# A change to a kernel

A Trainium2 kernel in raw Bass. Each change is traced through the code before it is run; then its result is given, and at the end why.

## The inputs

From the reference program:

~~~python
D_MODEL = 1024
BATCH = 1
SEQ = 512
DEPTH = 1
CHUNK = 64
MIX_WIDTH = D_MODEL
ATTN_WIDTH = MIX_WIDTH // 2
N_HEADS = 8
HEAD_DIM = ATTN_WIDTH // N_HEADS
POOL_WIDTH = MIX_WIDTH - ATTN_WIDTH
POOL_WINDOWS = (2, 4, 8, 16)
N_POOL_GROUPS = len(POOL_WINDOWS)
POOL_GROUP = POOL_WIDTH // N_POOL_GROUPS
IN_WIDTH = 3 * ATTN_WIDTH + N_HEADS + POOL_WIDTH
D_FF = -(-(8 * D_MODEL) // (3 * 256)) * 256
Q_BLOCK = 128
EPS = 1e-6
DEPTH_2 = 2
ROPE_THETA = 500000.0
NORM_EPS = 1e-6
N_MIXERS = 2
DA_HEADS = 8
DA_HEAD_DIM = D_MODEL // (2 * DA_HEADS)
DA_ROT = DA_HEAD_DIM // 4
MLA_HEADS = 16
MLA_Q_RANK = 384
MLA_KV_RANK = 256
MLA_NOPE = 64
MLA_ROPE = 32
MLA_V = 64
FFN_HIDDEN = 2816
CONV_WIDTH = 3
N_DA_LAYERS = (DEPTH_2 + N_MIXERS - 1) // N_MIXERS
N_MLA_LAYERS = DEPTH_2 // N_MIXERS
_drawn_inputs = setup_inputs
def setup_inputs(seed=0):
    out = dict(first_inputs(seed))
    for name, value in second_inputs(seed + 1).items():
        if name != "x":
            out[name + "_2"] = value
    return out
def setup_inputs(seed=0):
    import zlib
    import numpy as np
    out = dict(_drawn_inputs(seed))
    spreads = {}
    factors = {'attn_norm_g_2': 4.182,
     'ffn_norm_g_2': 6.633,
     'da_lam_q1_2': 8.0,
     'da_subln_g_2': 7.915,
     'mla_q_norm_g_2': 21.463,
     'mla_kv_norm_g_2': 23.728,
     'ffn_conv_b_2': 6.418,
     'final_norm_g_2': 32.286}
    for name, (base, spread) in spreads.items():
        noise = np.random.default_rng([zlib.crc32(name.encode()), seed]).standard_normal(out[name].shape)
        drawn = base * np.exp(spread * noise) if base else spread * noise
        out[name] = __import__('jax').numpy.asarray(drawn.astype(out[name].dtype))
    for name, factor in factors.items():
        out[name] = (out[name] * factor).astype(out[name].dtype)
    return out
~~~

## The kernel

This version passes the check below. Parts that the changes do not touch are left out, as marked.

~~~python
from contextlib import ExitStack
import concourse.bass as bass
from concourse import mybir
P = 128
S = 512
D = 1024
SLOT = 1024
FW = 528
EPS = 1e-6
PARTS = (range(0, 4), range(4, 8), range(8, 11))
BIG = float(2.0 ** 100)
F32 = mybir.dt.float32
F32R = mybir.dt.float32r
ALU = mybir.AluOpType
ACT = mybir.ActivationFunctionType
AX = mybir.AxisListType
C_ID, C_MA, C_MC, C_IH, C_ONE = 0, 128, 256, 384, 576
C_SEL = 704
C_GATE = 708
C_CDA, C_SDA = 714, 746
C_CML, C_SML = 778, 842
C_WF = 906
C_MQ, C_MK = 970, 986
C_END = 1002
V_N1, V_N2, V_FG, V_AN, V_FN, V_PS, V_QN, V_KN, V_SL, V_CV = 0, 8, 16, 24, 40, 56, 60, 63, 65, 66
V_END = 66 + 352
LN_EXP = "natural_log_exp_and_others"
NT, NFS, NB, NRAW, NSP = 34, 9, 8, 2, 3
STN = 8
WAIT = "wait"
SIGNALS = {
    "load": {}, "tri_load": {}, "bf_load": {}, "lam_load": {}, "fin_load": {}, "out_store": {},
    "whi": {"act": 1}, "wlo": {"dve": 1}, "hi": {"act": 1}, "lo": {"dve": 1},
    "gemm_f": {"pe": 1}, "gemm_t": {"pe": 1}, "mix": {"pe": 1}, "add": {"dve": 1},
    "warm": {"pe": 1}, "x_turn": {"pe": 1}, "x_copy_a": {"act": 1}, "x_copy_v": {"dve": 1},
    "vec": {"pe": 1, "act": 1}, "cvec": {"pe": 1, "act": 1}, "consts": {"act": 1}, "blank": {"pool": 1},
    "square": {"act": 1}, "acc": {"pool": 1}, "sums": {"pe": 1}, "root_in": {"dve": 1}, "root_ez": {"dve": 1}, "root_exp": {"act": 2}, "root_out": {"dve": 4},
    "eighth": {"dve": 1}, "both_in": {"dve": 2}, "both_out": {"dve": 2},
    "diag": {"dve": 1}, "over": {"pe": 1}, "over_copy": {"act": 1},
    "tok_qk": {"act": 1}, "tok_q": {"act": 1}, "tok_k": {"act": 1}, "tok_lat": {"act": 1}, "tok_f": {"act": 1},
    "rope": {"pool": 3}, "heads": {"pe": 1},
    "key_row": {"act": 1}, "score": {"pe": 1}, "pair": {"pe": 1}, "max": {"dve": 1}, "exp": {"act": 1},
    "p_one": {"dve": 2}, "p_two": {"dve": 3}, "z_sq": {"dve": 1}, "turn": {"pe": 1}, "value": {"pe": 1},
    "o_sq": {"act": 1}, "o_copy": {"act": 1}, "o_scale": {"dve": 1},
    "gate_in": {"dve": 2}, "gate_exp": {"act": 2}, "gate_log": {"dve": 2}, "gate_zero": {"pool": 1}, "gate_sum": {"pe": 1},
    "gate_rows": {"dve": 2},
    "scaled": {"dve": 1}, "silu": {"act": 1}, "tap2": {"act": 1}, "tap1": {"dve": 1}, "tap0": {"dve": 1},
    "prod": {"dve": 1}, "u_zero": {"pool": 1}, "window": {"pool": 1}, "ramp": {"pool": 1}, "less": {"dve": 1},
    "fg_cols": {"dve": 1}, "settle": {"dve": 1}, "lam_in": {"dve": 1}, "lam_exp": {"act": 1}, "lam": {"dve": 3},
    "lat_sq": {"act": 1}, "kv_mean": {"dve": 1}, "q_root": {"dve": 1}, "kpe_copy": {}, "mask_key": {"pool": 1}, "mask_query": {"pool": 1},
    "out_turn": {"pe": 1}, "out_copy": {"act": 1}, "out_add": {"dve": 1}, "out_sq": {"act": 1}, "out_in": {"dve": 1},
    "out_gain": {"dve": 1}, "out_root": {"act": 1}, "out_scale": {"dve": 1},
}
class Step:
    def __init__(self, kind, fields):
        self.kind = kind
        for name, value in fields.items():
            object.__setattr__(self, name, value)
class Group:
    done = turned = False
    gated = True
    heads = 8
class Slot:
    def __init__(self, i):
        self.i, self.free, self.ready = i, [], []
class Ring:
    def __init__(self, n):
        self.fr = [Slot(i) for i in range(n)]
    def get(self):
        s = self.fr.pop(0)
        s.ready = []
        return s
    def put(self, s, *done):
        s.free = list(done)
        self.fr.append(s)
class Engine:
    def __init__(self, e):
        self.e, self.past = e, {}
    def wait_ge(self, sem, count):
        if self.past.get(id(sem), 0) < count:
            self.past[id(sem)] = count
            self.e.wait_ge(sem, count)
def counts(items):
    out = []
    for x in items:
        if isinstance(x, list):
            out += counts(x)
        elif x is not None:
            out.append(x)
    return out
LAG = {"pe": 100.0, "act": 40.0, "dve": 40.0, "pool": 120.0}
HIDDEN = {"pe": 0.0, "act": 85.0, "dve": 80.0, "pool": 0.0}
PATIENCE = {"pe": 100.0, "act": 60.0, "dve": 60.0, "pool": 0.0}
def width_of(ap):
    n = 1
    for x in ap.shape[1:]:
        n *= x
    return n
def takes(kind, eng, f):
    def mm(n):
        return max(110.0, n / 2.26)
    def act(n, cols=0):
        return 170.0 + 93.0 * cols + 0.83 * n
    def dve(n):
        return 150.0 + 1.04 * n
# ... lines 106 to 125 left out
    if eng == "act":
        if kind in ("hi", "square"):
# ... lines 128 to 134 left out
        return {"tap2": 805.0, "silu": 625.0, "tok_qk": 890.0, "tok_q": 584.0, "tok_k": 482.0, "o_copy": 683.0,
                "key_row": 710.0, "root_exp": 450.0, "lat_sq": 660.0, "consts": 510.0, "vec": 220.0, "cvec": 470.0, "tok_f": 270.0,
                "gate_exp": 500.0, "lam_exp": 210.0}.get(kind, 600.0)
    if eng == "dve":
# ... lines 139 to 149 left out
        return {"add": 682.0, "tap1": 743.0, "tap0": 743.0, "settle": 745.0, "diag": 880.0, "root_in": 165.0, "root_ez": 165.0,
                "root_out": 760.0, "both_in": 370.0, "both_out": 370.0, "eighth": 170.0, "lam_in": 500.0, "lam": 500.0,
                "gate_in": 400.0, "gate_log": 560.0, "gate_rows": 1450.0, "out_in": 160.0, "z_sq": 160.0, "kv_mean": 170.0, "q_root": 170.0, "fg_cols": 160.0}.get(kind, 690.0)
    if kind == "rope":
        return 5000.0 if width_of(f["v1"]) == 256 else 2100.0
    return {"acc": 1675.0, "window": 1250.0, "ramp": 220.0}.get(kind, 120.0)
def build(nc, a, out):
    with ExitStack() as ctx:
        def sb(name, shape, dt):
            return ctx.enter_context(nc.sbuf_tensor(name, shape, dt))
        def sem(name):
            return ctx.enter_context(nc.semaphore(name))
        XT = sb("XT", [P, 8, S], F32)
        RAW = sb("RAW", [P, NRAW, SLOT], F32)
        WH = sb("WH", [P, NSP, SLOT], F32R)
        WL = sb("WL", [P, NSP, SLOT], F32R)
        R = sb("R", [P, NT, S], F32R)
        KT = sb("KT", [P, 16, S], F32R)
        PT = sb("PT", [P, 2, 20 * P], F32R)
        FS = sb("FS", [P, NFS, FW], F32)
        TOK = sb("TOK", [P, 4, 676], F32)
        RC = sb("RC", [P, 448], F32R)
        CN = sb("CN", [P, C_END], F32)
        VEC = sb("VEC", [P, V_END], F32)
        SM = sb("SM", [P, 672], F32)
        BK = [ctx.enter_context(nc.psum_tensor(f"bk{i}", [P, S], F32)) for i in range(NB)]
        on = {f"{kind}_{eng}": sem(f"{kind}_{eng}") for kind, engs in SIGNALS.items() for eng in engs}
        s_raw = [sem(f"s_raw{i}") for i in range(NRAW)]
        s_x = [sem(f"s_x{i}") for i in range(4)]
        s_id, s_n1, s_cv, s_cn, s_st, s_tri, s_lm, s_c, s_fin = (sem(n) for n in (
            "s_id", "s_n1", "s_cv", "s_cn", "s_st", "s_tri", "s_lm", "s_c", "s_fin"))
        s_out = [sem(f"s_out{i}") for i in range(8)]
        s_kpe = [sem(f"s_kpe{i}") for i in range(2)]
        IDN, ONES = CN[:, C_ID:C_ID + P], CN[:, C_ONE:C_ONE + P]
        MASK_C, MASK_H, UPPER, LOWER = RC[:, 0:P], RC[:, P:2 * P], RC[:, 320:448], RC[:, 256:384]
        def col(c):
            return VEC[:, c:c + 1]
        steps, made, newest = [], {}, {}
        def emit(kind, **fields):
            for eng, n in SIGNALS[kind].items():
                name = f"{kind}_{eng}"
                fields[eng + "0"] = made.get(name, 0)
                made[name] = fields[eng + "0"] + n
                newest[eng] = fields[eng] = (on[name], made[name])
            steps.append(Step(kind, fields))
            return steps[-1]
        strands, ready_at, free_at, tiled = [], {}, dict.fromkeys(LAG, 0.0), [False]
        def at_time(done):
            return ready_at.get((id(done[0]), done[1]), 0.0)
        def begins(eng, after):
            return max([free_at[eng]] + [at_time(d) + LAG[eng] for d in after])
        def emit(kind, **fields):
            t = None
            for eng, n in SIGNALS[kind].items():
                name = f"{kind}_{eng}"
                fields[eng + "0"] = made.get(name, 0)
                made[name] = fields[eng + "0"] + n
                newest[eng] = fields[eng] = (on[name], made[name])
                if n:
                    t = max(t or 0.0, begins(eng, fields.get("after", ())))
                    t += takes(kind, eng, fields)
                    if eng == "pe" and (kind == "pair") != tiled[0]:
                        t += 195.0
                        tiled[0] = kind == "pair"
                    ready_at[id(on[name]), made[name]] = t
                    free_at[eng] = t - HIDDEN[eng]
            st = Step(kind, fields)
            steps.append(st)
            return st
        def step(kind, **fields):
            return kind, fields
        class Strand:
            def __init__(self, gen, rank):
                self.gen, self.rank, self.next, self.over = gen, rank, None, False
            def go(self, st=None):
                try:
                    self.next = self.gen.send(st)
                except StopIteration:
                    self.next, self.over = None, True
        serial, hot = [0], []
        def spawn(gen, rank=1):
            serial[0] += 1
            strands.append(Strand(gen, (rank, serial[0])))
            return strands[-1]
        def run():
            while strands:
# ... lines 236 to 259 left out
                kind, fields = s.next
                s.go(emit(kind, **fields))
                if s.over:
                    strands.remove(s)
# ... lines 264 to 266 left out
        def bank(use="one"):
            while not banks.fr or taken[use] >= cap[use]:
                yield None
            taken[use] += 1
            b = banks.get()
            b.use = use
            return b
        def put_bank(b, *done):
            taken[b.use] -= 1
            banks.put(b, *done)
        def fslot():
            while not fsl.fr:
                yield None
            return fsl.get()
        smc = [0]
        def small(n):
            smc[0] += n
            return SM[:, smc[0] - n:smc[0]]
        class Pair:
            h = l = ready = None
        def fill(pair, n=0):
            while len(tiles.fr) < 2 + n:
                yield None
            pair.h, pair.l = tiles.get(), tiles.get()
            return pair
        queue = []
        def ticket():
            t = Group()
            queue.append(t)
            return t
        def fill_by(t, pairs):
            while queue[0] is not t:
                yield None
            for p in pairs:
                yield from fill(p, cap["kept"])
            queue.pop(0)
        def drop(pair, *done):
            tiles.put(pair.h, *done)
            tiles.put(pair.l, *done)
        def halves(dst_h, dst_l, src, after, scale=None, free=(), from_x=False):
            hi = yield step("hi", dst=dst_h, src=src, scale=1.0 if scale is None else scale, after=counts([*after, *free]))
            lo = yield step("lo", dst=dst_l, src=src, high=dst_h, scale=scale, from_x=from_x, after=[hi.act])
            return lo.dve
        def split_pair(pair, src, after, scale=None, rows=slice(0, P), from_x=False):
            h, l = pair.h, pair.l
            lo = yield from halves(R[rows, h.i, :], R[rows, l.i, :], src, after, scale, h.free + l.free, from_x)
            pair.ready = [lo]
            return lo
        chunks = []
        def chunk(nk, width, *pieces):
            chunks.append((nk, width, pieces))
        def wap(w, r0, nk, c0, cw):
            return w[r0:r0 + nk * P, c0:c0 + cw].rearrange("(t p) c -> p t c", p=P)
# ... lines 320 to 324 left out
        def plan_qk(w, g, qo, ko, nks=(2, 2, 2, 2)):
            k = 0
            for n in nks:
                chunk(n, 512, (0, wap(w, k * P, n, qo + g * 256, 256)), (256, wap(w, k * P, n, ko + g * 256, 256)))
                k += n
        def plan_v(w, g, vo, extra):
            if extra:
                for k, n in ((0, 3), (3, 3), (6, 2)):
                    chunk(n, 264, (0, wap(w, k * P, n, vo + g * 256, 256)), (256, wap(w, k * P, n, extra, 8)))
            else:
                for k in (0, 4):
                    chunk(4, 256, (0, wap(w, k * P, 4, vo + g * 256, 256)))
        def plan_rows(w, r0, nk, cs=(0, 512)):
            for c in cs:
                for k in range(0, nk, 2):
                    chunk(2, 512, (0, wap(w, r0 + k * P, 2, c, 512)))
        def plan_last_rows(w, r0):
            for k in (0, 1):
                chunk(1, 1024, (0, wap(w, r0 + k * P, 1, 0, 1024)))
        def plan_ffn(part, pieces, down, kept=False):
            for fb in PARTS[part]:
                for k in range(0, 8, 2):
                    chunk(2, 512, *[(256 * n, wap(w, k * P, 2, o + 256 * fb, 256)) for n, (w, o) in enumerate(pieces)])
            if kept:
                for k in range(0, 2 * len(PARTS[part]), 2):
                    for c in (0, 512):
                        chunk(2, 512, (0, wap(down, PARTS[part][0] * 256 + k * P, 2, c, 512)))
            else:
                plan_rows(down, PARTS[part][0] * 256, 2 * len(PARTS[part]))
# ... lines 354 to 390 left out
        def home(n):
            m, j = chunks[n][0] * chunks[n][1], n - kept
            if j < 0:
                return WH[:, n % NSP, 0:m], WL[:, n % NSP, 0:m]
            pairs = [KT[:, 2 * q:2 * q + 2, :].rearrange("p a c -> p (a c)") for q in range(8)]
            pairs += [PT[:, x, y * SLOT:y * SLOT + SLOT] for x in (0, 1) for y in (0, 1)]
            return pairs[j], pairs[len(PARTS[-1]) * 2 + j]
# ... lines 398 to 402 left out
        def coming(n, t):
            nk, width, _ = chunks[n]
            wires[0] = max(wires[0], t) + nk * width * P * 4 / 190.0
            ready_at[id(s_raw[n % NRAW]), landed[n]] = wires[0] + 2500.0
        def high_weights(which):
            for n in which:
                while NSP <= n < kept and n - NSP not in w_used or n >= NRAW and n not in lands or n >= kept and not Ms[3].valued:
                    yield None
                free = [] if n < NSP else [w_used[n - NSP]] if n < kept else counts([kfree, ptfree])
                w_split[n] = yield step("whi", n=n, m=chunks[n][0] * chunks[n][1], after=[(s_raw[n % NRAW], landed[n]), *free])
        def low_weights(which):
            for n in which:
                while n not in w_split:
                    yield None
                st = w_split[n]
                lo = w_low[n] = yield step("wlo", n=n, m=chunks[n][0] * chunks[n][1], after=[st.act])
                if n + NRAW < len(chunks):
                    emit("load", n=n + NRAW, of=lo)
                    lands[n + NRAW] = True
                    coming(n + NRAW, at_time(lo.dve))
        def weights():
            n = at[0]
            at[0] += 1
            while n not in w_low:
                yield None
            return n, chunks[n][0], w_low[n].dve
        def newest_use():
            return w_used[at[0] - 1]
# ... lines 431 to 464 left out
        def root(x, n, inv_d, after):
            v = small(n)
            st = yield step("root_in", x=x, v=v, inv_d=inv_d, after=counts(after))
            return (yield from root_of(v, n, st.dve))
        def root_of(v, n, done):
            l, y, c, o = (small(n) for _ in range(4))
            st = yield step("root_exp", v=v, l=l, y=y, after=[done])
            st = yield step("root_out", v=v, l=l, y=y, c=c, o=o, after=[st.act])
            return o, st.dve
# ... lines 474 to 476 left out
            def __init__(self, g=0, split=True, cols=None, sq_cols=None, bc=True, inv_d=1.0 / D, scaled=False):
                self.inv_d, self.bcast, self.scaled = inv_d, bc, scaled
                self.cols, self.sq_cols, self.g, self.split = cols, sq_cols, g, split
                self.sums = [None, None]
                self.whole = [0, 0]
                self.X = [Pair() for _ in range(8)] if split else []
                spawn(self.total(), 0)
            def feed(self, f, made=False):
                if self.split and not made:
                    spawn(self.make(f))
                spawn(self.square(f, 0), 2)
                if self.sq_cols is not None:
                    spawn(self.square(f, 1), 2)
            def make(self, f):
                yield from fill(self.X[f])
                sc = self.cols[:, f:f + 1] if self.cols is not None else col(self.g + f)
                yield from split_pair(self.X[f], XT[:, f, :], x_done[f], sc, from_x=True)
# ... lines 494 to 551 left out
            def use(self):
                self.uses += 1
                while self.spread is None:
                    yield None
            def used(self, done):
                self.uses -= 1
                if self.shut and not self.uses:
                    fsl.put(self.b, done)
            def free_x(self, *done):
                for pair in self.X:
                    drop(pair, *done)
        x_done = [[] for _ in range(8)]
        def add_x(nxt=None):
            def ev(m, bk, done):
                st = yield step("add", m=m, bank=bk.i, after=counts([done, x_done[m]]))
                x_done[m] = [st.dve]
                put_bank(bk, st.dve)
                if nxt:
                    nxt.feed(m)
            return ev
        def residual(O, nk, nxt=None):
            for c in (0, 1):
                yield from gemm_f(O, nk, 4, add_x(nxt), m0=4 * c)
            for pair in O:
                drop(pair, newest_use())
# ... lines 577 to 597 left out
        def landing(s, t):
            ready_at[id(s), 16] = t
            return (s, 16)
# ... lines 601 to 604 left out
        kfree = [[] for _ in range(16)]
# ... lines 606 to 613 left out
        ready_at[id(s_raw[0]), landed[0]], ready_at[id(s_raw[1]), landed[1]] = 5700.0, 6400.0
        wires[0] = 9000.0
        N = Norm(g=V_N1, scaled=True)
        flags = Group()
        flags.consts = flags.vec = flags.conv = False
        def warm():
            b = yield from bank("gemm")
            ready_at[id(blanked[0]), blanked[1]] = 1250.0
            while not made.get("gemm_t_pe", 0):
                st = yield step("warm", bank=b.i, i=blank.i, after=[blanked])
            tiles.put(blank, st.pe)
            put_bank(b, st.pe)
# ... lines 626 to 640 left out
        def x_copy(f, b, cut):
            st = yield step("x_copy_a" if f % 2 else "x_copy_v", f=f, bank=b.i, after=[cut])
            x_done[f] = [st.act if f % 2 else st.dve]
            put_bank(b, *x_done[f])
            cap["one"] = 4
            N.feed(f, made=True)
        def vectors(lo, hi):
            b = yield from bank()
            st = yield step("vec", bank=b.i, src=FS[0:hi, stg[0].i, 0:P], lo=lo, hi=hi, after=counts([b.free, (s_n1 if lo == 0 else s_st, 16 if lo == 0 else 128)]))
            put_bank(b, st.act)
            flags.vec = True
        def constants():
            while any(x.ready is None for x in N.X):
                yield None
            yield from vectors(V_N2, 66)
            fsl.put(stg[0], newest["act"])
            yield step("consts", after=[(s_cn, 16)])
            flags.consts = True
            b = yield from bank()
            st = yield step("cvec", bank=b.i, src=FS[0:88, stg[1].i, 0:4 * P], after=counts(b.free))
            put_bank(b, st.act)
            fsl.put(stg[1], st.act)
            flags.conv = True
# ... lines 664 to 673 left out
        ST = small(STN * 8)
        kset = [0]
        def turn_heads(c0, width, n, after, ups, put):
            b = yield from bank()
            st = yield step("heads", bank=b.i, c0=c0 + n * width, width=width, after=counts([b.free, after]))
            ups.append(st.pe)
            done = yield from put(n, BK[b.i], st.pe)
            put_bank(b, *done)
        def q_tiles(rows, Q):
            def put(n, bank, done):
                lo = yield from split_pair(Q[n], bank[0:rows, :], [done], rows=slice(0, rows))
                return [lo]
            return put
        def k_pair(base):
            def put(n, bank, done):
                i = base + 4 * n
                lo = yield from halves(KT[:, i, :], KT[:, i + 1, :], bank[:, :], [done], None, [kfree[i + x] for x in range(4)])
                kready[i] = [lo]
                return [lo]
            return put
        def k_tiles64(base):
            def put(n, bank, done):
                i = base + 2 * n
                while i not in lat.k:
                    yield None
                lo = yield from halves(KT[0:64, i, :], KT[0:64, i + 1, :], bank[0:64, :], [done], None, kfree[i] + kfree[i + 1])
                kready[i] = [lo, lat.k[i]]
                return [lo]
            return put
        def paired(groups, kind, lag, bundles):
# ... lines 704 to 710 left out
            def key_rows(n):
                G, h = pairs[n]
                while n * len(bundles) > state.scored + 1 or not (flags.consts and G.gated) or not tiles.fr:
                    yield None
                ck = tiles.get()
                st = yield step("key_row", dst=R[:, ck.i, :], src=G.ck, pair=G.p0 + h, after=counts([ck.free, G.ck_done]))
                ck.ready = [st.act]
                G.ckh[h] = ck
            def bundle(m):
# ... lines 720 to 746 left out
                for i in blocks:
                    L = state.units[4 * n + i] = Group()
# ... lines 749 to 784 left out
            def softmax_one(n, i, c):
                u, nk = 4 * n + i, (i + 1) * P
                while u not in state.units or state.units[u].p_done[c] is None:
                    yield None
                L, o = state.units[u], u % STN * 8 + c
                st = yield step("p_one", z=ST[:, o + 2:o + 3], rz=ST[:, o + 4:o + 5], p=FS[:, L.p[c].i, 0:nk], after=[L.p_done[c]])
                yield from turn_p(2 * u + c, 2 * n + c, i, L.p[c], st.dve)
# ... lines 792 to 844 left out
        def half_out(G, pair, odd, b, done):
            rows = slice(64 * odd, 64 * odd + 64)
            lo = yield from halves(R[rows, pair.h.i, :], R[rows, pair.l.i, :], BK[b.i][rows, :], [done], None, pair.h.free + pair.l.free)
            put_bank(b, lo)
            pair.half.append(lo)
            if len(pair.half) == 2:
                pair.ready = pair.half
            G.undone -= 1
            G.done = G.undone == 0
# ... lines 854 to 951 left out
        def new_group(G, nq):
            G.kbase = 8 * (kset[0] % 2)
            kset[0] += 1
            G.Q, G.V, G.O = [Pair() for _ in range(nq)], [Pair(), Pair()], [Pair(), Pair()]
            G.vready, G.vr, G.toks, G.cut, G.ups, G.split, G.valued = None, [], [], [], [], 0, False
            for p in G.O:
                p.half = []
        def in_line(*lists):
            for pairs in lists:
                t = ticket()
                spawn(fill_by(t, pairs), 0)
        def qkv_group(G, g, N, kind, spent, prior=None, before=None):
            new_group(G, 2)
            in_line(G.Q, G.V, G.O)
            def ev_qk(t, bk, done):
                free = tok_free if prior is None else prior.ups
                while N.rooted is None or len(free) < 4:
                    yield None
                st = yield step("tok_qk", t=t, bank=bk.i, rq=N.r8[:, t:t + 1], rk=N.r[:, t:t + 1],
                                after=counts([done, free, N.rooted]))
                G.toks.append(st.act)
                put_bank(bk, st.act)
# ... lines 974 to 989 left out
            def turn_q(n):
                while G.Q[n].h is None:
                    yield None
                yield from turn_heads(0, P, n, G.cut, G.ups, q_tiles(P, G.Q))
                G.split += 1
                G.turned = G.split == 4
            def turn_k(n):
                while before and not before.valued:
                    yield None
                yield from turn_heads(256, P, n, G.cut, G.ups, k_pair(G.kbase))
                G.split += 1
                G.turned = G.split == 4
# ... lines 1002 to 1004 left out
            def ev_v(t, bk, done):
                while N.rooted is None:
                    yield None
                res = []
                if extra:
                    st = yield step("tok_f", dst=G.flog[:, t * 8:t * 8 + 8], src=BK[bk.i][:, 256:264], r=N.r[:, t:t + 1],
                                    after=counts([done, N.rooted]))
                    res.append(st.act)
                    G.tflog.append(st.act)
                lo = yield from evict_v(G, t, BK[bk.i][:, 0:256], done, N.r, False)
                put_bank(bk, lo, *res)
# ... lines 1016 to 1023 left out
        FG = Group()
        def gates():
# ... lines 1026 to 1039 left out
            st = yield step("gate_exp", e1=e1, after=[st.dve])
            st = yield step("gate_log", dst=FS[:, lx.i, 0:S], z=z, e1=e1, after=[st.act, zero.pool])
            b = yield from bank()
            st = yield step("gate_sum", bank=b.i, lf=FS[:, lx.i, 0:S], tri=FS[:, tri.i, 0:S], after=counts([b.free, st.dve, (s_tri, 16)]))
# ... lines 1044 to 1061 left out
        def gates_over():
            yield from till(A1)
            fsl.put(FG.ckf, newest["act"])
            tiles.put(FG.cq, newest["pe"])
        PO, MX = [Pair() for _ in range(4)], [Pair() for _ in range(4)]
        pool_done = [0]
        def ev_pool(N):
            def ev(m, bk, done):
# ... lines 1070 to 1078 left out
                bufs = [(yield from fslot()), (yield from fslot())]
                now, sh, after = u, 1, counts([st.dve, zero.pool, bufs[0].free, bufs[1].free])
                for n in range(m + 1):
                    nx, lo = bufs[n % 2], 2 * sh - 1
                    st = yield step("window", dst=FS[:, nx.i, lo:FW], x=FS[:, now.i, lo:FW], y=FS[:, now.i, lo - sh:FW - sh],
                                    after=after)
                    now, sh, after = nx, 2 * sh, [st.pool]
                sums = FS[:, now.i, 16:FW]
                while not flags.consts:
                    yield None
                st = yield step("ramp", x=FS[:, now.i, 16:32], c=C_WF + 16 * m, after=after)
                st = yield step("less", dst=FS[:, u.i, 16:FW], s=sums, w=w, after=[st.pool])
                for f in bufs:
                    fsl.put(f, st.dve)
# ... lines 1093 to 1097 left out
        def mix():
            n, nk, split = yield from weights()
            for m in range(4):
                b = yield from bank("gemm")
                while PO[m].ready is None:
                    yield None
                st = yield step("mix", n=n, m=m, bank=b.i, x=(PO[m].h.i, PO[m].l.i), after=counts([split, PO[m].ready, b.free]))
                if m == 3:
                    w_used[n] = st.pe
                drop(PO[m], st.pe)
                spawn(mixed(m, b, st.pe))
        def mixed(m, b, done):
            yield from fill(MX[m])
            lo = yield from split_pair(MX[m], BK[b.i][:, :], [done], col(V_PS + m))
            put_bank(b, lo)
        def till(G):
            while not G.done:
                yield None
# ... lines 1116 to 1145 left out
        def value_plain(fb, keep, N, pairs):
            def ev(m, bk, done):
                yield from N.use()
                s = yield from fslot()
                st = yield step("scaled", dst=FS[:, s.i, 0:S], bank=bk.i, bc=N.bc, after=counts([done, N.spread, s.free]))
                N.used(st.dve)
                put_bank(bk, st.dve)
                yield from glu(m, keep, s, st.dve, pairs[m % 2])
            return ev
# ... lines 1155 to 1174 left out
        def settle(N):
            while N.spread is None or min(N.whole) < 8:
                yield None
            for f in range(8):
                st = yield step("settle", f=f, bc=N.bc, after=counts([N.spread, N.squared, x_done[f]]))
                x_done[f] = [st.dve]
            fsl.put(N.b, st.dve)
        def lam_sums():
            s = yield from fslot()
            emit("lam_load", i=s.i, after=counts(s.free))
            ready_at[id(s_lm), 64] = free_at["dve"] + 4000.0
            ls, subg = small(4), small(1)
            st = yield step("lam_in", i=s.i, ls=ls, after=[(s_lm, 64)])
            fsl.put(s, st.dve)
            st = yield step("lam_exp", ls=ls, after=[st.dve])
            st = yield step("lam", ls=ls, subg=subg, after=[st.act])
            for G in Gs:
                G.nlam, G.subg = ls[:, 3:4], subg
        lat = Group()
        lat.k, lat.ups, lat.toks = {}, [], []
        lat.rooted = None
        CX = [Pair() for _ in range(5)]
        Ms = [Group() for _ in range(4)]
        def ev_lat(NM, c0, width):
            def ev(t, bk, done):
                while NM.rooted is None or len(Gs[3].ups) < 4:
                    yield None
                st = yield step("tok_lat", t=t, c0=c0, width=width, bank=bk.i, r=NM.r[:, t:t + 1],
                                after=counts([done, Gs[3].ups, NM.rooted]))
                lat.toks.append(st.act)
                put_bank(bk, st.act)
            return ev
        def turn_lat(f):
            n = 4 if f < 3 else 8
            while len(lat.toks) < n:
                yield None
            yield from fill(CX[f])
            b = yield from bank()
            st = yield step("heads", bank=b.i, c0=f * P, width=P, after=counts([b.free, lat.toks[n - 4:n]]))
            lat.ups.append(st.pe)
            lo = yield from split_pair(CX[f], BK[b.i][:, :], [st.pe], col(V_QN + f))
            put_bank(b, lo)
        def sq_lat(ssq, c0, width, o):
            n = 4 if c0 == 0 else 8
            while len(lat.toks) < n:
                yield None
            jk = yield from fslot()
            free = counts([jk.free, lat.toks[n - 4:n]])
            for t in range(4):
                st = yield step("lat_sq", dst=FS[:, jk.i, 0:width], src=TOK[:, t, c0:c0 + width], z=ssq[:, o + t:o + t + 1],
                                after=free)
                free = [st.act]
            fsl.put(jk, st.act)
            return st.act
        def latents():
            ssq, rqs = small(8), small(4)
            yield from sq_lat(ssq, 0, 384, 0)
            lat.squared = yield from sq_lat(ssq, 384, 256, 4)
            st = yield step("kv_mean", x=ssq[:, 4:8], after=[lat.squared])
            r, rooted = yield from root(ssq[:, 0:8], 8, 1.0 / 384, [st.dve])
            lat.rkv, lat.rqs = r[:, 4:8], rqs
            st = yield step("q_root", dst=rqs, src=r[:, 0:4], after=[rooted])
            lat.rooted = st.dve
        def kpe():
            while len(lat.toks) < 8:
                yield None
            masked = yield step("mask_key", after=[])
            cs, sn = (CN[:, o:o + 64].rearrange("p (t c) -> p t c", c=16) for o in (C_CML, C_SML))
            s = yield from fslot()
            t1, t2 = (FS[:, s.i, o:o + 64].rearrange("p (t c) -> p t c", c=16) for o in (0, 64))
            st = yield step("rope", v1=TOK[:, :, 640:656], v2=TOK[:, :, 656:672], cs=cs, sn=sn, t1=t1, t2=t2,
                            after=counts([s.free, lat.toks]))
            fsl.put(s, st.pool)
            b = yield from bank()
            st = yield step("heads", bank=b.i, c0=576, width=100, after=counts([b.free, masked.pool, st.pool, lat.toks]))
            lat.ups.append(st.pe)
            lo = yield from halves(KT[64:100, 0, :], KT[64:100, 1, :], BK[b.i][64:100, :], [st.pe], None, kfree[0] + kfree[1])
            lat.k[0] = lo
            put_bank(b, lo)
            for n, (i0, i1) in enumerate(((2, 8), (8, 16))):
                emit("kpe_copy", n=n, i0=i0, i1=i1, after=counts([lo, kfree[i0:i1]]))
                ready_at[id(s_kpe[n]), 16] = at_time(lo) + 4500.0 + 2000.0 * n
                for i in range(i0, i1, 2):
                    lat.k[i] = (s_kpe[n], 16)
        def mla_group(G, g, prior, before):
            new_group(G, 4)
            G.heads, G.turned = 0, True
            G.tq, G.tk, G.qups, G.kups, G.rope = [], [], [], [], None
            in_line(G.V, G.O, *[[q] for q in G.Q])
            def free(part):
                while lat.rooted is None or len(lat.ups) < 6 or prior and len(prior.qups if part == "q" else prior.kups) < 4:
                    yield None
                return [lat.ups, lat.squared] if prior is None else prior.qups if part == "q" else prior.kups
            def ev_q(t, bk, done):
                after = yield from free("q")
                st = yield step("tok_q", t=t, bank=bk.i, r=lat.rqs[:, t:t + 1], after=counts([done, after, lat.rooted]))
                G.tq.append(st.act)
                put_bank(bk, st.act)
            def ev_kv(t, bk, done):
                bv = BK[bk.i][:, :].rearrange("p (h c) -> p h c", c=128)
                after = yield from free("k")
                st = yield step("tok_k", t=t, src=bv[:, :, 0:64], r=lat.rkv[:, t:t + 1], after=counts([done, after, lat.rooted]))
                G.tk.append(st.act)
                lo = yield from evict_v(G, t, bv[:, :, 64:128], done, lat.rkv, True)
                put_bank(bk, st.act, lo)
            def turn_in():
                while len(G.tq) < 4:
                    yield None
                if g == 0:
                    while len(lat.ups) < 6:
                        yield None
                    st = yield step("mask_query", after=[*lat.ups, lat.squared])
                    lat.masked = st.pool
                v = TOK[:, :, 0:400].rearrange("p t (h c) -> p t h c", c=100)
                cs, sn = (CN[:, o:o + 64].rearrange("p (t c) -> p t c", c=16).unsqueeze(2).to_broadcast([P, 4, 4, 16])
                          for o in (C_CML, C_SML))
                s = yield from fslot()
                t1, t2 = (FS[:, s.i, o:o + 256].rearrange("p (t h c) -> p t h c", t=4, c=16) for o in (0, 256))
                st = yield step("rope", v1=v[:, :, :, 64:80], v2=v[:, :, :, 80:96], cs=cs, sn=sn, t1=t1, t2=t2,
                                after=counts([s.free, G.tq]))
                fsl.put(s, st.pool)
                G.rope = [st.pool, lat.masked]
            def turn_k(n):
                while len(G.tk) < 4 or before and not before.valued or len(G.kups) < n:
                    yield None
                kready[G.kbase + 2 * n] = None
                yield from turn_heads(400, 64, n, G.tk, G.kups, k_tiles64(G.kbase))
            def turn_q(n):
                while G.rope is None or G.Q[n].h is None or len(G.qups) < n or len(G.kups) < n + 1:
                    yield None
                yield from turn_heads(0, 100, n, G.rope, G.qups, q_tiles(100, G.Q))
                while kready[G.kbase + 2 * n] is None or G.heads < n:
                    yield None
                G.heads += 1
# ... lines 1309 to 1321 left out
        def products():
# ... lines 1323 to 1345 left out
            def da_norm():
                last.n = Norm(cols=fgg, sq_cols=VEC[:, V_FG:V_FG + 8])
                return last.n
            yield from ffn(N2, value_plain, da_norm)
            ND = last.n
# ... lines 1351 to 1364 left out
            def mla_norm():
                last.n = Norm(g=V_AN + 8, bc=False)
                return last.n
            yield from ffn(N3, value_conv(0), mla_norm)
            NM = last.n
# ... lines 1370 to 1389 left out
        def way_out(O):
            gb = [(yield from fslot()), (yield from fslot())]
            emit("fin_load", at=[gb[0].i, gb[1].i], after=counts([gb[0].free, gb[1].free]))
            ready_at[id(s_fin), 32] = free_at["pe"] + 4000.0
            ws, xt = [], {}
            for ts in ((0, 1), (2,), (3,)):
# ... lines 1396 to 1419 left out
        def x_back(t, c, x):
            x.slot = x.ready = None
            x.free, x.dst = counts([Ms[3].qups, Ms[3].kups]), TOK[:, t, 0:S]
            if c:
                x.slot = yield from fslot()
                x.free, x.dst = x.slot.free, FS[:, x.slot.i, 0:S]
            b = yield from bank()
            st = yield step("out_turn", t=t, c=c, bank=b.i, after=counts([b.free, *x_done[4 * c:4 * c + 4]]))
            st = yield step("out_copy", dst=x.dst, bank=b.i, after=counts([st.pe, x.free]))
            put_bank(b, st.act)
            x.ready = st.act
        def block_out(t, bs, xs, gb):
            z, w, v = small(2), small(1), small(1)
            for c, (b, x) in enumerate(zip(bs, xs)):
                while x.ready is None:
                    yield None
# ... lines 1436 to 1443 left out
            st = yield step("out_scale", dst=xs[1].dst, r=r, g=FS[:, gb[1].i, 0:S], after=[rooted, (s_fin, 32)])
            emit("out_store", t=t, c=1, src=xs[1].dst, after=[st.dve])
            fsl.put(xs[1].slot, (s_out[2 * t + 1], 16))
            st = yield step("out_root", dst=xs[0].dst, r=r, after=[gained.dve, rooted])
            emit("out_store", t=t, c=0, src=xs[0].dst, after=[st.act])
        spawn(products(), 3)
        run()
        assert at[0] == len(chunks)
        def sync_program(e):
            w = Engine(e)
            def load(n):
                nk, width, pieces = chunks[n]
                dst = RAW[:, n % NRAW, 0:nk * width].rearrange("p (t c) -> p t c", c=width)
                for o, src in pieces:
                    e.dma_start(dst[:, :, o:o + src.shape[2]], src).then_inc(s_raw[n % NRAW], 16)
            x = a["x"][0]
            xq = x.rearrange("(t p) c -> p t c", p=P)
# ... lines 1461 to 1464 left out
            e.dma_start(TOK[:, :, 256:512], xq[:, :, 256:512]).then_inc(s_x[1], 16)
            e.dma_start(second[:, :, 0:256], xq[:, :, 512:768]).then_inc(s_x[2], 16)
            e.dma_start(second[:, :, 256:512], xq[:, :, 768:1024]).then_inc(s_x[3], 16)
            r0 = 0
            for name in ("norm1_g", "norm2_g", "final_g", "attn_norm_g_2", "ffn_norm_g_2", "pool_scale", "mla_q_norm_g_2",
                         "mla_kv_norm_g_2", "da_subln_g_2"):
                v = a[name].rearrange("(t p) -> t p", p=P) if name == "final_g" else a[name].rearrange("l (t p) -> (l t) p", p=P)
                if r0:
                    e.dma_start(FS[r0:r0 + v.shape[0], stg[0].i, 0:P], v).then_inc(s_st, 16)
                r0 += v.shape[0]
            e.dma_start(CN[:, P:C_END], a["cst"][:, P:C_END]).then_inc(s_cn, 16)
            cw, cb = a["ffn_conv_w_2"], a["ffn_conv_b_2"]
            for l in (0, 1):
                for half in (0, 1):
                    dst = FS[:, stg[1].i, (2 * l + half) * P:(2 * l + half + 1) * P]
                    for n, src in enumerate((cw[l, 2 * half], cw[l, 1] if half == 0 else cb[l])):
                        e.dma_start(dst[44 * n:44 * n + 44, :], src.rearrange("(t p) -> t p", p=P)).then_inc(s_cv, 16)
            for st in steps:
                if st.kind == "load":
                    w.wait_ge(*st.of.dve)
                    load(st.n)
                elif st.kind == "tri_load":
                    for done in st.after:
                        w.wait_ge(*done)
                    e.dma_start(st.dst, a["tri"]).then_inc(s_tri, 16)
                elif st.kind == "bf_load":
                    e.dma_start(st.dst, a["b_forget"][0].partition_broadcast(P)).then_inc(s_c, 16)
                elif st.kind == "kpe_copy":
                    for done in st.after:
                        w.wait_ge(*done)
                    dst = KT[64:100, st.i0:st.i1, :].bitcast(F32).rearrange("p (n x) c -> p n x c", x=2)
                    src = KT[64:100, 0:2, :].bitcast(F32).unsqueeze(1).to_broadcast(list(dst.shape))
                    e.dma_start(dst, src).then_inc(s_kpe[st.n], 16)
                elif st.kind == "lam_load":
                    for done in st.after:
                        w.wait_ge(*done)
                    for n, nm in enumerate(("da_lam_q1_2", "da_lam_k1_2", "da_lam_q2_2", "da_lam_k2_2")):
                        e.dma_start(FS[:, st.i, 64 * n:64 * n + 64], a[nm][0].partition_broadcast(P)).then_inc(s_lm, 16)
                elif st.kind == "fin_load":
                    for done in st.after:
                        w.wait_ge(*done)
                    for c in (0, 1):
                        src = a["final_norm_g_2"][512 * c:512 * c + 512].partition_broadcast(P)
                        e.dma_start(FS[:, st.at[c], 0:S], src).then_inc(s_fin, 16)
                elif st.kind == "out_store":
                    for done in st.after:
                        w.wait_ge(*done)
                    dst = out[0, st.t * P:st.t * P + P, 512 * st.c:512 * st.c + 512]
                    e.dma_start(dst, st.src).then_inc(s_out[2 * st.t + st.c], 16)
            for s in s_out:
                w.wait_ge(s, 16)
        def tensor_program(e):
            w = Engine(e)
            def three(dst, lh, ll, rh, rl, start, stop):
                e.matmul(dst, lh, rh, start=start, stop=False)
                e.matmul(dst, lh, rl, start=False, stop=False)
                return e.matmul(dst, ll, rh, start=False, stop=stop)
            def turn(dst, src, ident=IDN):
                return e.transpose(dst, src, ident)
            for st in steps:
# ... lines 1525 to 1527 left out
                if k == "gemm_f":
# ... lines 1529 to 1532 left out
                    wh, wl = (x.rearrange("p (t c) -> p t c", c=width) for x in home(st.n))
                    for j, (xh, xl) in enumerate(st.xs):
                        mm = three(BK[st.bank][:, :], wh[:, j, m:m + P], wl[:, j, m:m + P], R[:, xh, :], R[:, xl, :],
                                   st.start and j == 0, st.stop and j == top)
                    mm.then_inc(on["gemm_f_pe"], 1)
                elif k == "gemm_t":
# ... lines 1539 to 1543 left out
                    dst = BK[st.bank][:, 0:st.width]
                    for j, (xh, xl) in enumerate(st.xs):
                        e.matmul(dst, R[:, xh, t], wh[:, j, :], start=st.start and j == 0, stop=False)
                        e.matmul(dst, R[:, xl, t], wh[:, j, :], start=False, stop=False)
# ... lines 1548 to 1578 left out
                elif k == "sums":
                    for done in st.after:
                        w.wait_ge(*done)
                    for n, x in enumerate(st.xs):
                        for t in range(4):
                            mm = e.matmul(BK[st.bank][:, 4 * n + t:4 * n + t + 1], x[:, t * P:t * P + P], ONES[:, 0:1],
# ... lines 1585 to 1598 left out
                elif k == "score":
# ... lines 1600 to 1603 left out
                    qh, ql = R[r, st.q[0], q], R[r, st.q[1], q]
                    e.matmul(dst[:, 0:nk], qh, KT[r, st.kidx, 0:nk], start=True, stop=False)
                    e.matmul(dst[:, 0:nk], ql, KT[r, st.kidx, 0:nk], start=False, stop=False)
                    e.matmul(dst[:, 0:nk], qh, KT[r, st.kidx + 1, 0:nk], start=False, stop=True).then_inc(on["score_pe"], 1)
                elif k == "pair":
                    for done in st.after:
                        w.wait_ge(*done)
                    sides = (slice(0, 64), slice(64, 128))
                    for i, o, bs in st.parts:
                        nk, q = (i + 1) * P, slice(i * P, i * P + P)
                        two = [(r, BK[b][:, o:o + nk]) for r, b in zip(sides, bs)]
                        for x, y in ((0, 0), (1, 0), (0, 1)):
                            for r, dst in two:
                                e.matmul(dst, R[r, st.q[x], q], KT[r, st.kidx + y, 0:nk], start=x == y, stop=False)
                        if st.gate is None:
                            for r, dst in two:
# ... lines 1620 to 1636 left out
                elif k == "value":
                    for done in st.after:
                        w.wait_ge(*done)
                    for j, (vh, vl, o) in enumerate(st.vs):
                        g0, n = (5 * (3 - j) if st.odd else 6 * j + 1) * P, (4 - j) * P
                        mm = three(BK[st.bank][:, j * P:S], R[:, vh, o:o + P], R[:, vl, o:o + P], PT[:, 0, g0:g0 + n],
# ... lines 1643 to 1658 left out
        def vector_program(e):
            w = Engine(e)
            def times_add(dst, x, s, y, o0, o1):
                return e.scalar_tensor_tensor(out=dst, in0=x, scalar=s, in1=y, op0=o0, op1=o1)
            for st in steps:
# ... lines 1664 to 1676 left out
                        e.tensor_tensor(st.dst, st.src, high, ALU.subtract).then_inc(on["lo_dve"], 1)
# ... lines 1678 to 1758 left out
                elif k == "gate_in":
# ... lines 1760 to 1762 left out
                    z3, f3 = (x.rearrange("p (t h) -> p t h", h=8) for x in (st.z, st.flog))
                    e.tensor_tensor(z3, f3, st.bf.unsqueeze(1).to_broadcast([P, 4, 8]), ALU.add).then_inc(on["gate_in_dve"], 1)
                    w.wait_ge(on["gate_in_dve"], 1)
                    times_add(st.e1, st.z, -1.0, st.z, ALU.mult, ALU.max).then_inc(on["gate_in_dve"], 1)
                elif k == "gate_log":
# ... lines 1768 to 1771 left out
                    for half in (0, 1):
                        times_add(halves[:, :, half, 0:8, :], z4, 0.0, e4, ALU.min, ALU.subtract).then_inc(on["gate_log_dve"], 1)
                elif k == "gate_rows":
                    for done in st.after:
# ... lines 1776 to 1981 left out
        def gpsimd_program(e):
            w = Engine(e)
            for st in steps:
                k = st.kind
                if k == "blank":
                    e.memset(R[:, st.i, :].bitcast(F32), 1.0).then_inc(on["blank_pool"], 1)
                    w.wait_ge(*st.pool)
                elif k == "vec":
                    w.wait_ge(*st.act)
# ... lines 1991 to 2038 left out
_INS = ["x", "norm1_g", "w_in", "b_forget", "w_pool", "pool_scale", "w_out", "norm2_g", "w_gate", "w_up", "w_down",
# ... lines 2040 to 2070 left out
def kernel(**inputs):
# ... lines 2072 to 2078 left out
    for name in _INS + ["cst", "tri"]:
        a = consts[name] if name in consts else _np.ascontiguousarray(inputs[name])
        arrays[f"in_{name}_dram"] = a
        args[name] = nc.dram_tensor(f"in_{name}_dram", a.shape, _mybir.dt.from_np(a.dtype), kind="ExternalInput").ap()
    out = nc.dram_tensor("out_0_dram", (1, 512, 1024), _mybir.dt.float32, kind="ExternalOutput").ap()
# ... lines 2084 to 2087 left out
~~~

## The check

Each version is built for the chip and then run in the instruction-level simulator with its race detector on. The run must end, and the outputs must be finite and agree with the reference within bounds. A version can fail by a data race, a semaphore race, a deadlock, NaN or inf, wrong values, a read of memory that it has not written, or a refusal by the build. The simulator fills memory that was never written with NaN and refuses most reads of bytes that still belong to an earlier tile. The race detector takes semaphore waits and drains, with what follows from them, as order. Queue order serves between TensorE's matmuls and transposes, except in the row-tile case below; on another engine it does not order a compute instruction's write after an earlier compute instruction's read, whatever the distance. It also counts as data races, when nothing orders them, two engines on one PSUM bank and 32-partition quadrant, reads included; two matmuls from different row tiles of one tiling mode into one bank and quadrant; and two Pool instructions in which different Q7 cores both read or both write the same 16 partitions, the cores being counted from each operand's start partition. A wait on an engine's compute instruction covers its earlier compute instructions. Most reads of SBUF or PSUM bytes last written under another tensor's name are refused, padding included.

## Change 1, to the kernel above

~~~diff
--- before.py
+++ after.py
@@ -47,7 +47,7 @@
     "scaled": {"dve": 1}, "silu": {"act": 1}, "tap2": {"act": 1}, "tap1": {"dve": 1}, "tap0": {"dve": 1},
     "prod": {"dve": 1}, "u_zero": {"pool": 1}, "window": {"pool": 1}, "ramp": {"pool": 1}, "less": {"dve": 1},
     "fg_cols": {"dve": 1}, "settle": {"dve": 1}, "lam_in": {"dve": 1}, "lam_exp": {"act": 1}, "lam": {"dve": 3},
-    "lat_sq": {"act": 1}, "kv_mean": {"dve": 1}, "q_root": {"dve": 1}, "kpe_copy": {}, "mask_key": {"pool": 1}, "mask_query": {"pool": 1},
+    "lat_sq": {"act": 1}, "kv_mean": {"dve": 1}, "q_root": {"dve": 1}, "mask_key": {"pool": 1}, "mask_query": {"pool": 1},
     "out_turn": {"pe": 1}, "out_copy": {"act": 1}, "out_add": {"dve": 1}, "out_sq": {"act": 1}, "out_in": {"dve": 1},
     "out_gain": {"dve": 1}, "out_root": {"act": 1}, "out_scale": {"dve": 1},
 }
@@ -179,7 +179,6 @@
         s_id, s_n1, s_cv, s_cn, s_st, s_tri, s_lm, s_c, s_fin = (sem(n) for n in (
             "s_id", "s_n1", "s_cv", "s_cn", "s_st", "s_tri", "s_lm", "s_c", "s_fin"))
         s_out = [sem(f"s_out{i}") for i in range(8)]
-        s_kpe = [sem(f"s_kpe{i}") for i in range(2)]
         IDN, ONES = CN[:, C_ID:C_ID + P], CN[:, C_ONE:C_ONE + P]
         MASK_C, MASK_H, UPPER, LOWER = RC[:, 0:P], RC[:, P:2 * P], RC[:, 320:448], RC[:, 256:384]
         def col(c):
@@ -1248,14 +1247,13 @@
             b = yield from bank()
             st = yield step("heads", bank=b.i, c0=576, width=100, after=counts([b.free, masked.pool, st.pool, lat.toks]))
             lat.ups.append(st.pe)
-            lo = yield from halves(KT[64:100, 0, :], KT[64:100, 1, :], BK[b.i][64:100, :], [st.pe], None, kfree[0] + kfree[1])
-            lat.k[0] = lo
+            four = BK[b.i][64:100, :].unsqueeze(1).to_broadcast([36, 4, S])
+            for base in (0, 8):
+                lo = yield from halves(KT[64:100, base:base + 8:2, :], KT[64:100, base + 1:base + 8:2, :], four, [st.pe], None,
+                                       counts(kfree[base:base + 8]))
+                for i in range(base, base + 8, 2):
+                    lat.k[i] = lo
             put_bank(b, lo)
-            for n, (i0, i1) in enumerate(((2, 8), (8, 16))):
-                emit("kpe_copy", n=n, i0=i0, i1=i1, after=counts([lo, kfree[i0:i1]]))
-                ready_at[id(s_kpe[n]), 16] = at_time(lo) + 4500.0 + 2000.0 * n
-                for i in range(i0, i1, 2):
-                    lat.k[i] = (s_kpe[n], 16)
         def mla_group(G, g, prior, before):
             new_group(G, 4)
             G.heads, G.turned = 0, True
@@ -1489,12 +1487,6 @@
                     e.dma_start(st.dst, a["tri"]).then_inc(s_tri, 16)
                 elif st.kind == "bf_load":
                     e.dma_start(st.dst, a["b_forget"][0].partition_broadcast(P)).then_inc(s_c, 16)
-                elif st.kind == "kpe_copy":
-                    for done in st.after:
-                        w.wait_ge(*done)
-                    dst = KT[64:100, st.i0:st.i1, :].bitcast(F32).rearrange("p (n x) c -> p n x c", x=2)
-                    src = KT[64:100, 0:2, :].bitcast(F32).unsqueeze(1).to_broadcast(list(dst.shape))
-                    e.dma_start(dst, src).then_inc(s_kpe[st.n], 16)
                 elif st.kind == "lam_load":
                     for done in st.after:
                         w.wait_ge(*done)
~~~

### Trace

1. The hunks, in order.
- Hunk 1: the kind "kpe_copy" leaves SIGNALS; it had no engine signal.
- Hunk 2: the two semaphores `s_kpe` are removed.
- Hunk 3, in `kpe()`: one `halves` call into KT[64:100, 0] and KT[64:100, 1] plus two DMA copies becomes two `halves` calls. Each writes four high and four low KT tiles from `four`, a broadcast of `BK[b.i][64:100, :]` to [36, 4, 512]. `lat.k[i]` now holds a `lo_dve` count. `put_bank(b, lo)` uses the last `lo`.
- Hunk 4: the "kpe_copy" branch leaves `sync_program`.

2. Do the indices cover what the DMA covered? Trip base=0: high `0:8:2` = tiles 0,2,4,6; low `1:8:2` = 1,3,5,7. Trip base=8: high `8:16:2` = 8,10,12,14; low `9:16:2` = 9,11,13,15. Each operand is [36, 4, 512], with a step of 1024 elements in the middle dim. A KT row is 16 × 512 = 8192 elements; the furthest low element is 7·512 + 511 past base, inside the row. The old copy put the pair (0,1) into pairs 2..7 and 8..15, even high and odd low. The new writes give the same layout and the same values, under the name KT.

3. Are the keys of `lat.k` complete? `k_tiles64` has `i = base + 2 * n` and `while i not in lat.k`, with kbase 0 or 8 and n 0..3: keys 0,2,4,6,8,10,12,14. The new loop sets exactly those. `kready[i] = [lo, lat.k[i]]` now carries `(on["lo_dve"], count)`, and the count of trip 0 covers tiles 0..7, since the "lo" step waited for its "hi" step. The removed waits were `lo` and `kfree[i0:i1]` on the sync queue, and `(s_kpe[n], 16)` at the readers; the `kfree` waits and the readers' wait have a counterpart.

4. Write after read on KT. `counts(kfree[base:base + 8])` goes in as `free`, and the "hi" step has `after=counts([*after, *free])`. The "lo" step has `after=[hi.act]`, so its writes to the odd tiles follow the same waits by chain. The old code read `kfree[2:8]` and `kfree[8:16]` after the first `halves`; the new code reads `kfree[0:8]` one `halves` earlier. `kpe()` starts only at `len(lat.toks) >= 8`, which by `ev_lat` needs `NM.rooted` and `len(Gs[3].ups) >= 4`. The lines that set `kfree` and spawn `kpe` are left out (products, paired), so this is not closed from the print and is not counted.

5. The PSUM bank, step by step. `halves` is:
`hi = yield step("hi", ..., after=counts([*after, *free]))`
`lo = yield step("lo", ..., src=src, high=dst_h, ..., after=[hi.act])`
Call the four steps H0, L0, H8, L8. Let `hi_act` reach a after H0 and `lo_dve` reach d after L0.
- H0, ScalarE: reads bank b, partitions 64..99; waits on `st.pe` and kfree[0:8].
- L0, VectorE: `e.tensor_tensor(st.dst, st.src, high, ALU.subtract)` reads bank b, partitions 64..99; waits `hi_act >= a`.
- H8, ScalarE: reads bank b, partitions 64..99; its list is `[st.pe]` plus kfree[8:16].
- L8, VectorE: waits on H8's count.
Partitions 64..99 lie in quadrants 64-95 and 96-127, for both engines.

6. Is H8 ordered after L0? The loop passes `[st.pe]` again on trip base=8; the `lo` of trip 0 is only stored in `lat.k` and then overwritten. `st.pe` is the "heads" transpose, emitted before H0. The entries of kfree[8:16] stand for readers of KT tiles in attention groups that precede the MLA keys; the printed readers of KT are the TensorE steps "score" and "pair". No MLA score on these tiles can be among them as a successor of L0 for base 8, because `k_tiles64(8)` stalls until `lat.k[8]` is set, after L8. So H8 has no wait of its own on `lo_dve >= d`. H8 is ready as soon as ScalarE has finished H0, the moment at which L0 also starts. Each touches 2048 elements a partition, about 1.9 µs on ScalarE and 2.3 µs on VectorE, so they overlap almost wholly when emitted back to back. The Trainium skill, PSUM — Partial Sum Buffer, states that a ScalarE read and a VectorE read on one bank and quadrant collide, and the check counts such a pair as a data race. In the passing code the bank had one "hi" and one "lo", ordered by `hi.act`; the second "hi" is new.

7. Could another strand close the gap? A wait on a later VectorE instruction covers L0, and ScalarE's waits hold for what follows on its queue. A ScalarE step emitted between L0 and H8 that waits on a VectorE step emitted after L0 would order the pair, for example "root_exp" after "root_in" in `latents`, or a `put_bank` count taken by a TensorE step that feeds ScalarE. The strand offers H8 directly after L0 is emitted. By `begins`, H8 can start at `free_at["act"]`, earlier than any step that depends on L0's end, unless kfree[8:16] is late. If kfree[8:16] is late, because Gs[3] is still scoring, the TensorE count it names might follow a VectorE softmax step emitted after L0. But the kfree counts are read right after L0 is emitted, so they name steps emitted by then; the strand resumes inside `s.go(emit(...))`, with no other emit in between. Those steps cannot depend on L0. Only ScalarE neighbours emitted in the interval remain, and the choosing lines of `run` are left out.

8. Release of the bank. `put_bank(b, lo)` carries L8. L8 follows H8 by wait, H8 follows H0 on ScalarE, and a wait on L8 covers L0. The next TensorE writer is ordered after all four reads.

9. Legality. A 36-partition operand from partition 64 keeps dim 0 as the partition dim; the step-0 middle dim is an element step on a source. "lo" has one PSUM input and one SBUF input, both starting at 64, within the limit of one PSUM tensor input. The bodies of "hi" in `scalar_program` and the forming of `high` are left out, as is `takes`; `width_of` multiplies all free dims and accepts three. Whether ScalarE takes a step-0 PSUM read, the Trainium skill does not say. No space grows and two semaphores are freed.

10. Deadlock. The new steps wait only on counts emitted earlier, so no cycle forms among the queues.

11. Weighing. Indices, keys, values and the bank release close. The pair L0 and H8 reads one bank in two quadrants from two engines with no printed wait between them, and only a chance neighbour on ScalarE could order it. A refusal of the three-dim operands rests on unseen lines and ranks below. The forecast is a data race, a PSUM bank conflict on `BK[b.i][64:100]` between the first "lo" and the second "hi".

Verdict before the run: it fails with a data race (chance of passing: 14 in 100).

### Result

The version failed with a data race.

~~~text
PsumBankConflict: PSUM bank conflict (core 0): DVE READ(bk7) and the earlier Activation READ(bk7) both use PSUM bank 7, partitions 64-95, and nothing orders them: the earlier instruction is Activation instruction #794 and engine DVE is only synchronized with Activation instructions through #792.
Prior Instruction I-16779 : ACT Activation out=[dt.float32r@KT_set+528384:[[8192, 36], [1024, 4], [1, 512]]] in=[dt.float32@bk7_set+32768:[[512, 36], [0, 4], [1, 512]], 0, 1, 0] func=ActivationFunctionType.Copy  update:S[hi_act]++1
Current Instruction I-13503 : DVE TensorTensor wait:S[hi_act]>=227 out=[dt.float32r@KT_set+524800:[[8192, 36], [1024, 4], [1, 512]]] in=[dt.float32@bk7_set+32768:[[512, 36], [0, 4], [1, 512]], dt.float32@KT_set+524288:[[8192, 36], [1024, 4], [1, 512]]] op=AluOpType.subtract  update:S[lo_dve]++1
~~~

## Trying a fix

Step 6 found it: Activation #794 is H8, reading `bk7` into KT+528384. The DVE instruction is L0, writing KT+524800 after `hi_act` >= 227, which orders only H0 before it. The repeated `[st.pe]` leaves H8 free to overlap; its list must name L0's `lo`.

~~~diff
--- before.py
+++ after.py
@@ -1249,6 +1249,7 @@
             lat.ups.append(st.pe)
             four = BK[b.i][64:100, :].unsqueeze(1).to_broadcast([36, 4, S])
+            lo = st.pe
             for base in (0, 8):
-                lo = yield from halves(KT[64:100, base:base + 8:2, :], KT[64:100, base + 1:base + 8:2, :], four, [st.pe], None,
+                lo = yield from halves(KT[64:100, base:base + 8:2, :], KT[64:100, base + 1:base + 8:2, :], four, [lo], None,
                                        counts(kfree[base:base + 8]))
                 for i in range(base, base + 8, 2):
~~~

H0 waits on `st.pe`, L0 on H0, H8 on L0 and L8 on H8, so the four bank reads form one chain, and the "heads" write precedes it through H0. No count or space changes, and every wait names an earlier emission. What remains is a fault the first one hid: the `kfree` lists taken for eight tiles at once, set in left-out lines, or a changed emission order elsewhere. Passing is likely. Chance of passing: 86 in 100.

The patched version passed the check.

The patched version passed, so the checker accepts the chain H0, L0, H8, L8 and found no second fault in the `kfree` lists; it was not run on a chip. The patch cures the fault: the new wait joins two reads that had no order. It keeps the whole change, eight tiles per trip and no DMA copies.

## Why change 1 failed

Two engines on one PSUM bank and quadrant need an order, reads included: the check's rule. Before the change the bank had one "hi" and one "lo", ordered by `after=[hi.act]`.

A chip could be harmed wherever the two reads overlap (not run): the Trainium skill, PSUM — Partial Sum Buffer, states that a ScalarE read overlapping a VectorE read there raises `PSUM_COLLISION` and mostly returns wrong data.

The trace in hindsight. The forecast was right, and step 6 decided it.

Step 7 left open, on the left-out lines of `run`, whether a ScalarE neighbour orders the pair; none did, since the message says that nothing orders the two reads. Steps 6 and 7 rested in part on the left-out lines that set `kfree`. Step 6's list of the printed KT readers was incomplete: a "lo" step on VectorE also reads the high tile that its "hi" wrote, as the message shows at KT+524288; the conflict does not turn on it. Step 9's legality doubt is settled for the build: it accepted `[[512, 36], [0, 4], [1, 512]]`; on a chip, not run. Step 4's doubt about reading `kfree[0:8]` earlier was no second fault: the patched version keeps that read, which the checker accepted.

To carry over. When a change makes two engines access one PSUM bank and quadrant in a loop, check that every pair of accesses from different engines is ordered, across trips as well as within one, by a direct wait or through a chain of waits. A common wait on the TensorE producer does not order them. Read against read needs an order too.
